# A change to a kernel

A Trainium2 kernel in Tile. Each change is traced through the code before it is run; then its result is given, and at the end why.

## The inputs

From the reference program:

~~~python
D_MODEL = 1024
BATCH = 1
SEQ = 1024
DEPTH = 1
CHUNK = 64
Q_BLOCK = 128
GMLP_BLOCK = 128
A_GROUPS = 4
A_GDIM = 64
A_WIDTH = A_GROUPS * A_GDIM
B_HEADS = 4
B_QK_DIM = 64
B_V_DIM = 2 * B_QK_DIM
B_WIDTH = B_HEADS * B_V_DIM
C_HEADS = 4
C_HEAD_DIM = 64
C_WIDTH = C_HEADS * C_HEAD_DIM
IDX_HEADS = 8
IDX_DIM = 32
TOPK_MAX = 256
MIX_WIDTH = A_WIDTH + B_WIDTH + C_WIDTH
FFN_HIDDEN = -(-8 * D_MODEL // (3 * 256)) * 256
OFF_A_U = 0
OFF_A_V = OFF_A_U + A_WIDTH
OFF_B_Q = OFF_A_V + A_WIDTH
OFF_B_K = OFF_B_Q + B_HEADS * 2 * B_QK_DIM
OFF_B_V = OFF_B_K + B_HEADS * 2 * B_QK_DIM
OFF_C_Q = OFF_B_V + B_WIDTH
OFF_C_K = OFF_C_Q + C_WIDTH
OFF_C_V = OFF_C_K + C_WIDTH
OFF_I_Q = OFF_C_V + C_WIDTH
OFF_I_K = OFF_I_Q + IDX_HEADS * IDX_DIM
OFF_I_W = OFF_I_K + IDX_DIM
IN_WIDTH = OFF_I_W + IDX_HEADS
DEEPNORM_ALPHA = (2 * DEPTH) ** 0.25
DEEPNORM_BETA = (8 * DEPTH) ** -0.25
LN_EPS = 1e-5
kernel_name = 'hybrid_gmlp_diffattn_dsa_deepnorm'
_drawn_inputs = setup_inputs
def setup_inputs(seed: int = 0) -> dict:
    key = jax.random.key(seed)
    ks = jax.random.split(key, 20)
    f32 = jnp.float32
    nrm = lambda k, shape: jax.random.normal(k, shape, dtype=f32)
    return {
        'x': nrm(ks[0], (BATCH, SEQ, D_MODEL)),
        'w_in': nrm(ks[1], (DEPTH, D_MODEL, IN_WIDTH)) * D_MODEL ** -0.5,
        'gmlp_w_s': nrm(ks[2], (DEPTH, A_GROUPS, GMLP_BLOCK, GMLP_BLOCK)) * GMLP_BLOCK ** -0.5,
        'gmlp_b_s': 1.0 + 0.1 * nrm(ks[3], (DEPTH, A_GROUPS, GMLP_BLOCK)),
        'gmlp_ln_g': 1.0 + 0.05 * nrm(ks[4], (DEPTH, A_GROUPS, A_GDIM)),
        'gmlp_ln_b': 0.02 * nrm(ks[5], (DEPTH, A_GROUPS, A_GDIM)),
        'lam_q1': 0.1 * nrm(ks[6], (DEPTH, B_QK_DIM)),
        'lam_k1': 0.1 * nrm(ks[7], (DEPTH, B_QK_DIM)),
        'lam_q2': 0.1 * nrm(ks[8], (DEPTH, B_QK_DIM)),
        'lam_k2': 0.1 * nrm(ks[9], (DEPTH, B_QK_DIM)),
        'diff_subln_g': 1.0 + 0.05 * nrm(ks[10], (DEPTH, B_V_DIM)),
        'w_out': nrm(ks[11], (DEPTH, MIX_WIDTH, D_MODEL)) * MIX_WIDTH ** -0.5 * DEEPNORM_BETA,
        'ln1_g': 1.0 + 0.05 * nrm(ks[12], (DEPTH, D_MODEL)),
        'ln1_b': 0.02 * nrm(ks[13], (DEPTH, D_MODEL)),
        'w_gu': nrm(ks[14], (DEPTH, D_MODEL, 2 * FFN_HIDDEN)) * D_MODEL ** -0.5,
        'w_down': nrm(ks[15], (DEPTH, FFN_HIDDEN, D_MODEL)) * FFN_HIDDEN ** -0.5 * DEEPNORM_BETA,
        'ln2_g': 1.0 + 0.05 * nrm(ks[16], (DEPTH, D_MODEL)),
        'ln2_b': 0.02 * nrm(ks[17], (DEPTH, D_MODEL)),
    }
def setup_inputs(seed=0):
    import zlib
    import numpy as np
    out = dict(_drawn_inputs(seed))
    spreads = {}
    factors = {'gmlp_b_s': 3.781,
     'gmlp_ln_g': 8.0,
     'gmlp_ln_b': 37.243,
     'lam_q1': 200.0,
     'lam_k1': 2.678,
     'lam_k2': 200.0,
     'diff_subln_g': 3.55,
     'ln2_b': 2.881}
    for name, (base, spread) in spreads.items():
        noise = np.random.default_rng([zlib.crc32(name.encode()), seed]).standard_normal(out[name].shape)
        drawn = base * np.exp(spread * noise) if base else spread * noise
        out[name] = jnp.asarray(drawn.astype(out[name].dtype))
    for name, factor in factors.items():
        out[name] = (out[name] * factor).astype(out[name].dtype)
    return out
~~~

## The kernel

This version passes the check below.

~~~python
import math
from contextlib import ExitStack
import concourse.bass as bass
import concourse.tile as tile
from concourse import mybir
from concourse.masks import make_identity
from concourse._compat import with_exitstack
F32 = mybir.dt.float32
F32R = mybir.dt.float32r
BF16 = mybir.dt.bfloat16
I32 = mybir.dt.int32
AF = mybir.ActivationFunctionType
OP = mybir.AluOpType
AX = mybir.AxisListType
P = 128
S = 1024
DM = 1024
NT = S // P
KC = DM // P
FF = 2816
NF = FF // P
G = 2
B_Q, B_K, B_V = 512, 1024, 1536
C_Q, C_K, C_V = 2048, 2304, 2560
I_Q, I_K, I_W = 2816, 3072, 3104
IN_W = 3112
NH = 4
SLOPES = [2.0 ** (-2.0 * (h + 1)) for h in range(NH)]
TOPK = 256
ALPHA = 2.0 ** 0.25
LAM_INIT = 0.8 - 0.6 * math.exp(0.0)
EPS = 1e-5
BIG = 3.0e38
GC = math.sqrt(2.0 / math.pi)
SEL_BLOCKS = [2, 3, 4, 5, 6, 7]
def pieces(n):
    r = []
    o = 0
    while o < n:
        w = min(512, n - o)
        r.append((o, max(w, 256)))
        o += w
    return r
@with_exitstack
def trunk(
    ctx: ExitStack,
    tc: tile.TileContext,
    x, w_in, w_s, b_s, a_g, a_b, lq1, lk1, lq2, lk2, sub_g,
    w_out, ln1_g, ln1_b, w_gu, w_down, ln2_g, ln2_b, out,
):
    nc = tc.nc
    x2 = x[0]
    win = w_in[0].rearrange("(k p) e -> p k e", p=P)
    wout = w_out[0].rearrange("(k p) d -> p k d", p=P)
    wgu = w_gu[0].rearrange("(k p) f -> p k f", p=P)
    wdn = w_down[0]
    pool = ctx.enter_context(tc.tile_pool(name="pool", bufs=1))
    psum = ctx.enter_context(tc.tile_pool(name="psum", bufs=2, space=bass.MemoryType.PSUM))
    dram = ctx.enter_context(tc.tile_pool(name="dram", bufs=1, space=bass.MemoryType.DRAM))
    def tl(tag, bufs, name, shape=(P, 1024), dt=F32):
        return pool.tile(list(shape), dt, tag=tag, bufs=bufs, name=name)
    def st(name, shape=(P, 1024), dt=F32R):
        return tl("st", 12, name, shape, dt)
    def pp(name, shape=(P, 1024), dt=F32):
        return tl("p", 4, name, shape, dt)
    def vt(name, shape=(P, 4, 256)):
        return tl("v", 3, name, shape)
    def big(name):
        return tl("big", 4, name, (P, KC, 512), F32R)
    def small(name, w=1, dt=F32, bufs=5):
        return pool.tile([P, w], dt, tag=f"s_{name}", bufs=bufs, name=name)
    def ps_mm(name):
        return psum.tile([P, 512], F32, tag="mm", bufs=2, name=name)
    def ps_tr(name):
        return psum.tile([P, 512], F32, tag="tr", bufs=2, name=name)
    def ps_qk(name):
        return psum.tile([P, 512], F32, tag="qk", bufs=3, name=name)
    def ps_av(name):
        return psum.tile([P, 512], F32, tag="av", bufs=1, name=name)
    def f(ap):
        return ap.bitcast(F32)
    V, A, GP = nc.vector, nc.scalar, nc.gpsimd
    def sub(eng, o, a, b):
        eng.tensor_tensor(o, a, b, OP.subtract)
    def rawload(src, name, shape):
        raw = tl("raw", 2, f"raw_{name}", shape)
        nc.sync.dma_start(raw, src)
        return raw
    def wsplit(raw, name, shape, lo_eng, hi=None, lo=None):
        if hi is None:
            hi = tl("hi", 3, f"hi_{name}", shape, F32R)
            lo = tl("lo", 3, f"lo_{name}", shape, F32R)
        if lo_eng is GP:
            GP.tensor_scalar(hi, raw, 1.0, 1.0, op0=OP.mult, op1=OP.mult)
        else:
            A.activation(hi, raw, AF.Copy)
        sub(lo_eng, lo, raw, f(hi))
        return hi, lo
    def wload(src, name, shape, lo_eng, hi=None, lo=None):
        return wsplit(rawload(src, name, shape), name, shape, lo_eng, hi, lo)
    def mm3(ps, lh, ll, rh, rl, first, last):
        nc.tensor.matmul(ps, lh, rh, start=first, stop=False)
        nc.tensor.matmul(ps, lh, rl, start=False, stop=False)
        nc.tensor.matmul(ps, ll, rh, start=False, stop=last)
    def row_bcast(vec, n):
        return bass.AP(tensor=vec.tensor, offset=vec.offset, ap=[[0, P], [1, n]])
    ident = pool.tile([P, P], F32, name="ident")
    make_identity(nc, ident)
    mhalf = pool.tile([P, 8], F32, name="mhalf")
    V.memset(mhalf, -0.5)
    def rsqrt(o, var, eps, w, pre=None):
        t = small(f"rv{w}", w)
        if pre is None:
            V.tensor_scalar(t, var, eps, None, op0=OP.add)
        else:
            V.tensor_scalar(t, var, pre, eps, op0=OP.mult, op1=OP.add)
        GP.tensor_tensor(o, t, mhalf[:, 0:w], OP.pow)
    xTh = [big(f"xTh{i}") for i in range(2)]
    xTl = [big(f"xTl{i}") for i in range(2)]
    def transpose_split(src, th, tl_, col, wide=False):
        for q in range(0, KC, 4):
            ps = (ps_qk if wide else ps_tr)("pst")
            for j in range(4):
                nc.tensor.transpose(ps[:, j * P:(j + 1) * P], src[:, (q + j) * P:(q + j + 1) * P], ident)
            v = ps.rearrange("p (a b) -> p a b", a=4)
            o = th[:, q:q + 4, col:col + P]
            A.activation(o, v, AF.Copy)
            sub(V, tl_[:, q:q + 4, col:col + P], v, f(o))
    MK = 72
    xr = []
    for t in range(NT):
        xr.append(st(f"x_{t}", dt=F32))
        nc.sync.dma_start(xr[t], x2[t * P:(t + 1) * P, :])
        if t == 3:
            riq = [rawload(win[:, :, I_Q:I_Q + P], "iq0", [P, KC, P])]
            rk = tl("raw", 2, "raw_ik", (P, KC, MK))
            nc.sync.dma_start(rk[:, :, 0:32], win[:, :, I_K:I_K + 32])
            nc.sync.dma_start(rk[:, :, 32:72], win[:, :, I_K:I_K + 40])
    for t in range(NT):
        transpose_split(xr[t], xTh[t // 4], xTl[t // 4], (t % 4) * P, t % 2 == 0)
    dist = tl("dist", 1, "dist")
    di = pp("di", dt=I32)
    GP.iota(di, pattern=[[-1, S]], base=896, channel_multiplier=1)
    dn = pp("dn")
    V.tensor_copy(dist, di)
    V.tensor_scalar(dn, dist, -1.0, None, op0=OP.mult)
    V.tensor_tensor(dist, dist, dn, OP.min)
    V.memset(dist[0:64, 960:1024], -BIG)
    def proj_t(wh, wl, m, half, w0=0, w=512):
        ps = ps_mm("psp")
        for k in range(KC):
            mm3(ps[0:m, w0:w0 + w], wh[:, k, 0:m], wl[:, k, 0:m],
                xTh[half][:, k, w0:w0 + w], xTl[half][:, k, w0:w0 + w], k == 0, k == KC - 1)
        return ps
    ikh, ikl = wsplit(rk, "ik", [P, KC, MK], GP)
    kst = st("kst")
    iwT = pp("iwT", (8, S))
    for half in range(2):
        ps = proj_t(ikh, ikl, MK, half)
        sl = slice(half * 512, half * 512 + 512)
        A.activation(kst[0:64, sl], ps[0:64], AF.Copy)
        sub(V, kst[64:128, sl], ps[0:64], f(kst[0:64, sl]))
        V.tensor_scalar(iwT[:, sl], ps[64:72], 0.0625, None, op0=OP.mult)
    iw = pool.tile([P, NT, 8], F32, name="iw")
    pw = ps_tr("psw")
    for t in range(NT):
        nc.tensor.transpose(pw[:, t * 8:(t + 1) * 8], iwT[:, t * P:(t + 1) * P], ident[0:8, 0:8])
    V.tensor_copy(iw, pw[:, 0:64].rearrange("p (a b) -> p a b", a=NT))
    qst = []
    for c in range(2):
        if c == 1:
            riq.append(rawload(win[:, :, I_Q + P:I_Q + 2 * P], "iq1", [P, KC, P]))
        wh, wl = wsplit(riq[c], f"iq{c}", [P, KC, P], GP)
        hq = st(f"hq{c}", (P, 768))
        lq = st(f"lq{c}", (P, 768))
        for half, w0, w in ((0, 256, 256), (1, 0, 512)):
            ps = proj_t(wh, wl, P, half, w0, w)
            o = half * 512 + w0 - 256
            A.activation(hq[:, o:o + w], ps[:, w0:w0 + w], AF.Copy)
            sub(V, lq[:, o:o + w], ps[:, w0:w0 + w], f(hq[:, o:o + w]))
        for j in range(4):
            q = st(f"qst{c}_{j}", (P, 768))
            for r in range(4):
                srct = hq if r % 2 == 0 else lq
                nc.sync.dma_start(f(q[32 * r:32 * r + 32, :]), f(srct[32 * j:32 * j + 32, :]))
            qst.append(q)
    lamv = []
    for nm, (a, b) in enumerate(((lq1, lk1), (lq2, lk2))):
        ta = pp("la", (P, 64))
        tb = pp("lb", (P, 64))
        nc.sync.dma_start(ta, row_bcast(a, 64))
        nc.sync.dma_start(tb, row_bcast(b, 64))
        V.tensor_tensor(ta, ta, tb, OP.mult)
        r = small(f"lr{nm}", 1, bufs=1)
        V.tensor_reduce(out=r, in_=ta, axis=AX.X, op=OP.add)
        A.activation(r, r, AF.Exp)
        lamv.append(r)
    neglam = small("neglam", 1, bufs=1)
    sub(V, neglam, lamv[1], lamv[0])
    V.tensor_scalar(neglam, neglam, LAM_INIT, None, op0=OP.subtract)
    subg = pool.tile([P, P], F32, name="subg")
    nc.sync.dma_start(subg, row_bcast(sub_g, P))
    V.tensor_scalar(subg, subg, 1.0 - LAM_INIT, None, op0=OP.mult)
    def proj_n(col, evac):
        ws = [wload(win[:, g * 4:(g + 1) * 4, col:col + 256], f"n{col}_{g}", [P, 4, 256], GP) for g in range(2)]
        yield
        for t in range(0, NT, 2):
            ps = ps_mm("psn")
            for r in range(2):
                sl = slice((t % 4 + r) * P, (t % 4 + r) * P + P)
                o = ps[:, 256 * r:256 * r + 256]
                for k in range(KC):
                    wh, wl = ws[k // 4]
                    mm3(o, xTh[t // 4][:, k, sl], xTl[t // 4][:, k, sl],
                        wh[:, k % 4], wl[:, k % 4], k == 0, k == KC - 1)
            evac(t, ps)
            yield
    def values(col, name, tiles):
        def ev(t, ps):
            v = ps.rearrange("p (a b) -> p a b", a=2)
            for m in range(2):
                if t == 0:
                    tiles.append(vt(f"{name}{m}", (P, NT, P)))
                A.activation(tiles[m][:, t:t + 2], v[:, :, m * P:m * P + P], AF.Copy)
        return proj_n(col, ev)
    mixd = [dram.tile([P, DM], F32, name=f"mixd{i}") for i in range(NT)]
    x1d = [dram.tile([P, DM], F32, name=f"x1d{i}") for i in range(NT)]
    sc_all = tl("sc", 1, "sc_all", (P, 4224))
    SC = {}
    o = 0
    for i in SEL_BLOCKS:
        SC[i] = sc_all[:, o:o + P * (i + 1)]
        o += P * (i + 1)
    def index():
      for i in SEL_BLOCKS:
        n = P * (i + 1)
        for h in range(8):
            r = pp("rl")
            for o, w in pieces(n):
                ps = ps_qk("psi")
                nc.tensor.matmul(ps[:, 0:w], qst[h][:, (i - 2) * P:(i - 1) * P], kst[:, o:o + w], start=True, stop=True)
                w = min(w, n - o)
                A.activation(r[:, o:o + w], ps[:, 0:w], AF.Relu)
            wcol = iw[:, i, h:h + 1]
            if h == 0:
                GP.tensor_scalar(SC[i], r[:, 0:n], wcol, 1.0, op0=OP.mult, op1=OP.mult)
            elif h == 1:
                GP.tensor_scalar(r[:, 0:n], r[:, 0:n], wcol, 1.0, op0=OP.mult, op1=OP.mult)
                GP.tensor_tensor(SC[i], SC[i], r[:, 0:n], OP.add)
            else:
                V.scalar_tensor_tensor(SC[i], r[:, 0:n], wcol, SC[i], op0=OP.mult, op1=OP.add)
            if h == 7:
                V.memset(SC[i][0:64, n - 64:n], -BIG)
            yield
    def gmlp():
        wsr = pp("wsr", (P, 4, P))
        nc.sync.dma_start(wsr, w_s[0].rearrange("g t s -> t g s"))
        gm = st("gm", dt=F32)
        wst = gm[:, 0:512].rearrange("p (g c) -> p g c", g=4)
        pt = ps_tr("psg")
        for g in range(4):
            nc.tensor.transpose(pt[:, g * P:(g + 1) * P], wsr[:, g], ident)
        V.tensor_copy(wst, pt.rearrange("p (a b) -> p a b", a=4))
        V.memset(wst[64:128, :, 0:64], 0.0)
        ga = gm[:, 512:1024].rearrange("p (g c) -> p g c", g=2)
        nc.sync.dma_start(ga[:, 0], row_bcast(a_g, 256))
        nc.sync.dma_start(ga[:, 1], row_bcast(a_b, 256))
        bs = small("bs", 4, bufs=1)
        with nc.allow_non_contiguous_dma("bias columns"):
            nc.sync.dma_start(bs, b_s[0].rearrange("g t -> t g"))
        def gelu2(ps):
            tt = st("g1", (P, 2, 512), F32)
            t0, t1 = tt[:, 0], tt[:, 1]
            A.activation(t0, ps, AF.Copy)
            A.activation(t1, t0, AF.Square)
            V.tensor_scalar(t1, t1, 0.044715 * GC, GC, op0=OP.mult, op1=OP.add)
            V.tensor_tensor(t1, t1, t0, OP.mult)
            A.activation(t1, t1, AF.Tanh)
            V.scalar_tensor_tensor(t1, t1, 1.0, t0, op0=OP.add, op1=OP.mult)
            return t0, t1
        sgs = [st(f"sg{q}", (P, 2, 512), F32) for q in range(2)]
        def q8(ap):
            return ap.rearrange("p (g c) -> p g c", g=8)
        def ev_v(t, ps):
            t0, t1 = gelu2(ps)
            mu = small("gmu", 8, bufs=2)
            va = small("gva", 8, bufs=2)
            rs = small("grs", 8, bufs=2)
            V.tensor_reduce(out=mu, in_=q8(t1), axis=AX.X, op=OP.add)
            V.tensor_scalar(mu, mu, 1.0 / 64, None, op0=OP.mult)
            V.tensor_tensor(q8(t1), q8(t1), mu[:, :, None].to_broadcast([P, 8, 64]), OP.subtract)
            A.activation(t0, t1, AF.Square)
            V.tensor_reduce(out=va, in_=q8(t0), axis=AX.X, op=OP.add)
            rsqrt(rs, va, 4.0 * EPS, 8, pre=1.0 / 64)
            V.tensor_tensor(q8(t1), q8(t1), rs[:, :, None].to_broadcast([P, 8, 64]), OP.mult)
            t2 = t1.rearrange("p (r c) -> p r c", r=2)
            GP.tensor_tensor(t2, t2, ga[:, 0:1].to_broadcast([P, 2, 256]), OP.mult)
            GP.tensor_tensor(t2, t2, ga[:, 1:2].to_broadcast([P, 2, 256]), OP.add)
            sg = ps_tr("sg")
            for r in range(2):
                for g in range(4):
                    o = 256 * r + 64 * g
                    nc.tensor.matmul(sg[:, o:o + 64], wst[:, g], t1[:, o:o + 64], start=True, stop=True)
            sd = sgs[t // 4][:, (t // 2) % 2]
            b4 = bs[:, None, :, None].to_broadcast([P, 2, 4, 64])
            V.tensor_tensor(sd.rearrange("p (r g c) -> p r g c", r=2, g=4), sg.rearrange("p (r g c) -> p r g c", r=2, g=4), b4, OP.add)
        gv = proj_n(256, ev_v)
        def ev_u(t, ps):
            t0, t1 = gelu2(ps)
            V.scalar_tensor_tensor(t1, t1, 0.5, sgs[t // 4][:, (t // 2) % 2], op0=OP.mult, op1=OP.mult)
            for r in range(2):
                nc.sync.dma_start(mixd[t + r][:, 0:256], t1[:, 256 * r:256 * r + 256])
        return gv, proj_n(0, ev_u)
    ACT_B = [5, 6, 7]
    DVE_B = [2, 3, 4]
    NB = 3
    keys = {}
    for e in "da":
        keys[e] = pool.tile([P, NB], I32, name=f"key_{e}")
        V.memset(keys[e], 0)
    lim = pool.tile([P, NB], F32, name="lim")
    for j, i in enumerate(ACT_B):
        V.memset(lim[:, j:j + 1], 2.0 * (TOPK - 0.25) - P * (i + 1))
    junk_d = pool.tile([P, P * (DVE_B[-1] + 1)], BF16, name="junk_d")
    junk_a = pool.tile([P, S], BF16, name="junk_a")
    def as_float(dst, k):
        t = small("bt", NB, I32, 2)
        V.tensor_scalar(t, k, 31, 0x7FFFFFFF, op0=OP.arith_shift_right, op1=OP.bitwise_and)
        V.scalar_tensor_tensor(dst, k, -1, t, op0=OP.bitwise_xor, op1=OP.bitwise_xor)
    zero = pool.tile([P, NB], I32, name="zero")
    V.memset(zero, 0)
    flips = {}
    def bisect(b, e):
        key = keys[e]
        cnt = small(f"cnt_{e}", NB, F32, 2)
        fl = small(f"fl_{e}", NB, I32, 2)
        if b == 31:
            cf = zero
        else:
            cf = small(f"cf_{e}", NB, I32, 2)
            V.scalar_tensor_tensor(cf, key, 1 << b, flips[e], op0=OP.bitwise_or, op1=OP.bitwise_xor)
        if e == "d":
            for j, i in enumerate(DVE_B):
                V.tensor_scalar(junk_d[:, 0:P * (i + 1)], SC[i], f(cf)[:, j:j + 1], None,
                                op0=OP.is_ge, op1=OP.add, accum_out=cnt[:, j:j + 1])
            V.tensor_scalar(fl, cnt, TOPK - 0.25, None, op0=OP.is_ge)
        else:
            for j, i in enumerate(ACT_B):
                A.activation(junk_a[:, 0:P * (i + 1)], SC[i], AF.Sign, bias=f(cf)[:, j:j + 1], accum_out=cnt[:, j:j + 1])
            V.tensor_tensor(fl, cnt, lim, OP.is_ge)
        V.scalar_tensor_tensor(key, fl, b, key, op0=OP.logical_shift_left, op1=OP.bitwise_or)
        if b == 31:
            m = pool.tile([P, NB], I32, name=f"flip_{e}")
            V.tensor_scalar(m, key, 31, 0x7FFFFFFF, op0=OP.arith_shift_right, op1=OP.bitwise_and)
            V.tensor_scalar(m, m, -1 if e == "d" else 0x7FFFFFFF, None, op0=OP.bitwise_xor)
            flips[e] = m
    def settle():
        key = keys["a"]
        lo = small("nlo", NB, I32, 1)
        hi = small("nhi", NB, I32, 1)
        ca = small("nca", NB, I32, 1)
        V.tensor_scalar(lo, key, 0xFFFF, None, op0=OP.bitwise_and)
        V.tensor_scalar(lo, lo, 1, None, op0=OP.add)
        V.tensor_scalar(hi, key, 16, 0xFFFF, op0=OP.logical_shift_right, op1=OP.bitwise_and)
        V.tensor_scalar(ca, lo, 16, None, op0=OP.logical_shift_right)
        V.tensor_tensor(hi, hi, ca, OP.add)
        V.tensor_scalar(lo, lo, 0xFFFF, None, op0=OP.bitwise_and)
        nxt = small("nxt", NB, I32, 1)
        V.scalar_tensor_tensor(nxt, hi, 16, lo, op0=OP.logical_shift_left, op1=OP.bitwise_or)
        cf = small("ncf", NB, I32, 1)
        as_float(cf, nxt)
        cnt = small("ncnt", NB, F32, 1)
        for j, i in enumerate(ACT_B):
            junk = pp("junk", dt=F32)
            V.tensor_scalar(junk[:, 0:P * (i + 1)], SC[i], f(cf)[:, j:j + 1], None,
                            op0=OP.is_ge, op1=OP.add, accum_out=cnt[:, j:j + 1])
        fl = small("nfl", NB, I32, 1)
        V.tensor_scalar(fl, cnt, TOPK - 0.25, None, op0=OP.is_ge)
        V.copy_predicated(key, fl, nxt)
    thrs = {}
    def select(i):
        e = "d" if i in DVE_B else "a"
        j = (DVE_B if e == "d" else ACT_B).index(i)
        if e not in thrs:
            thrs[e] = pool.tile([P, NB], I32, name=f"thr_{e}")
            as_float(thrs[e], keys[e])
        n = P * (i + 1)
        th = f(thrs[e])[:, j:j + 1]
        eq = pp("eq")[:, 0:n]
        cum = pp("cum")[:, 0:n]
        nj = small("need", bufs=2)
        V.tensor_scalar(eq, SC[i], th, None, op0=OP.is_gt, op1=OP.add, accum_out=nj)
        V.tensor_scalar(nj, nj, -1.0, float(TOPK), op0=OP.mult, op1=OP.add)
        V.tensor_scalar(eq, SC[i], th, None, op0=OP.is_equal)
        V.tensor_tensor_scan(cum, eq, eq, 0.0, OP.add, OP.bypass)
        V.scalar_tensor_tensor(eq, cum, nj, eq, op0=OP.is_gt, op1=OP.mult)
        V.scalar_tensor_tensor(eq, SC[i], th, eq, op0=OP.is_lt, op1=OP.add)
        V.scalar_tensor_tensor(SC[i], eq, -BIG, dist[:, S - n:S], op0=OP.mult, op1=OP.min)
    def q_stacks(col, scales, name, res):
        wh, wl = wload(win[:, :, col:col + P], name, [P, KC, P], GP)
        yield
        q0 = st(f"{name}_0")
        q1 = st(f"{name}_1")
        res += [q0, q1]
        for half in range(2):
            ps = proj_t(wh, wl, P, half)
            sl = slice(half * 512, half * 512 + 512)
            A.activation(q0[0:64, sl], ps[0:64], AF.Copy, scale=scales[0])
            A.activation(q1[64:128, sl], ps[64:128], AF.Copy, scale=scales[1])
            V.scalar_tensor_tensor(q0[64:128, sl], ps[0:64], scales[0], f(q0[0:64, sl]), op0=OP.mult, op1=OP.subtract)
            V.scalar_tensor_tensor(q1[0:64, sl], ps[64:128], scales[1], f(q1[64:128, sl]), op0=OP.mult, op1=OP.subtract)
            yield
    def k_stacks(col, name, rh, rl):
        wh, wl = wload(win[:, :, col:col + P], name, [P, KC, P], GP)
        yield
        kh = [st(f"{name}_h{m}") for m in range(2)]
        kl = [st(f"{name}_l{m}") for m in range(2)]
        rh += kh
        rl += kl
        for half in range(2):
            ps = proj_t(wh, wl, P, half)
            sl = slice(half * 512, half * 512 + 512)
            for m in range(2):
                a = slice(64 * m, 64 * m + 64)
                b = slice(64 - 64 * m, 128 - 64 * m)
                A.activation(kh[m][a, sl], ps[a], AF.Copy)
                sub(V, kl[m][a, sl], ps[a], f(kh[m][a, sl]))
                nc.sync.dma_start(f(kh[m][b, sl]), f(kh[m][a, sl]))
                nc.sync.dma_start(f(kl[m][b, sl]), f(kl[m][a, sl]))
            yield
    def softmax(i, q, kh, kl, bias, slope):
        n = P * (i + 1)
        p = pp("p")
        nm = None
        sm = small("sm")
        for o, w in pieces(n):
            ps = ps_qk("psq")
            nc.tensor.matmul(ps[:, 0:w], q[:, i * P:(i + 1) * P], kh[:, o:o + w], start=True, stop=False)
            nc.tensor.matmul(ps[:, 0:w], q[:, i * P:(i + 1) * P], kl[:, o:o + w], start=False, stop=True)
            w = min(w, n - o)
            prev = BIG if nm is None else nm
            nm = small(f"nm{o}")
            V.tensor_tensor_reduce(out=p[:, o:o + w], in0=ps[:, 0:w], in1=bias[:, o:o + w], scale=-slope, scalar=prev,
                                   op0=OP.add, op1=OP.min, accum_out=nm)
        A.activation(p[:, 0:n], p[:, 0:n], AF.Exp, bias=nm, scale=-1.0, accum_out=sm)
        return p, sm
    def attend(i, a, vsl, ps):
        nk = i + 1
        for j0 in range(0, nk, 4):
            jn = min(4, nk - j0)
            pt = ps_tr("psa")
            for j in range(jn):
                nc.tensor.transpose(pt[:, j * P:(j + 1) * P], a[:, (j0 + j) * P:(j0 + j + 1) * P], ident)
            at = tl("at", 3, "at", (P, 512))
            A.activation(at[:, 0:jn * P], pt[:, 0:jn * P], AF.Copy)
            for j in range(jn):
                nc.tensor.matmul(ps, at[:, j * P:(j + 1) * P], vsl(j0 + j), start=(j0 + j == 0), stop=(j0 + j == nk - 1))
    def diff_unit(h, i, qs, kh, kl, vb):
        n = P * (i + 1)
        bias = dist[:, S - n:S]
        p1, s1 = softmax(i, qs[0], kh[0], kl[0], bias, SLOPES[h])
        p2, s2 = softmax(i, qs[1], kh[1], kl[1], bias, SLOPES[h])
        r1, r2 = small("r1"), small("r2")
        V.reciprocal(r2, s2)
        V.scalar_tensor_tensor(r2, s1, neglam, r2, op0=OP.mult, op1=OP.mult)
        V.scalar_tensor_tensor(p1[:, 0:n], p2[:, 0:n], r2, p1[:, 0:n], op0=OP.mult, op1=OP.add)
        V.reciprocal(r1, s1)
        ps = ps_av("pso")
        attend(i, p1, lambda j: vb[:, j], ps[:, 0:P])
        ss = small("ss")
        A.activation(junk_a[:, 0:P], ps[:, 0:P], AF.Square, scale=r1, accum_out=ss)
        rs = small("rs")
        rsqrt(rs, ss, EPS, 1, pre=1.0 / P)
        V.tensor_tensor(rs, rs, r1, OP.mult)
        ob = tl("o", 2, "ob", (P, P))
        V.scalar_tensor_tensor(ob, ps[:, 0:P], rs, subg, op0=OP.mult, op1=OP.mult)
        nc.sync.dma_start(mixd[i][:, 256 + h * P:256 + (h + 1) * P], ob)
    bits = list(range(31, -1, -1))
    def bisect_steps(n):
        for _ in range(min(n, len(bits))):
            b = bits.pop(0)
            bisect(b, "a")
            bisect(b, "d")
            if not bits:
                settle()
    def run(gen, n=100):
        for _ in range(n):
            if next(gen, 0) == 0:
                break
    def stream(gens):
        gens = list(gens)
        for j, g in enumerate(gens):
            if j == 0:
                run(g, 1)
            k = 0
            for _ in g:
                k += 1
                if k == 1 and j + 1 < len(gens):
                    run(gens[j + 1], 1)
                yield
    def heads(qcol, kcol, scales, name):
        r = ([], [], [])
        return r, [q_stacks(qcol, scales, f"{name}q", r[0]), k_stacks(kcol, f"{name}k", r[1], r[2])]
    vb, vc = [[], []], []
    v01, v23, vcg = values(B_V, "vb0", vb[0]), values(B_V + 256, "vb2", vb[1]), values(C_V, "vc", vc)
    hb, gb = zip(*[heads(B_Q + h * P, B_K + h * P, [0.125 / SLOPES[h]] * 2, f"b{h}") for h in range(NH)])
    hc, gc = zip(*[heads(C_Q + c * P, C_K + c * P, [0.125 / SLOPES[2 * c], 0.125 / SLOPES[2 * c + 1]], f"c{c}")
                   for c in range(2)])
    ix = index()
    fill = stream([v01, *gb[0], *gb[1], *gb[2], v23, *gb[3], vcg, *gc[0]])
    for q in range(6):
        run(ix, 8)
        run(fill, 1)
    nfill = [6, 8, 4, 8]
    nstep = [10, 12, 7, 3]
    for h in range(NH):
        qs, kh, kl = hb[h]
        if h == 0:
            run(fill, 2)
            nfill[0] -= 2
        for i in range(NT):
            diff_unit(h, i, qs, kh, kl, vb[h // 2][h % 2])
            run(fill, nfill[h] * (i + 1) // NT - nfill[h] * i // NT)
            bisect_steps(nstep[h] * (i + 1) // NT - nstep[h] * i // NT)
            if h == 3 and i in (5, 6):
                select(i - 3)
    gv, gu = gmlp()
    fill = stream([gv, gu, *gc[1]])
    def dsa_pair(c, i):
        n = P * (i + 1)
        bias = SC[i] if i in SC else dist[:, S - n:S]
        oc = tl("o", 2, "oc", (P, P))
        q, kh, kl = hc[c]
        ps = ps_av("psc")
        for m in range(2):
            h = 2 * c + m
            p, r = softmax(i, q[m], kh[m], kl[m], bias, SLOPES[h])
            V.reciprocal(r, r)
            hs = slice(64 * m, 64 * m + 64)
            attend(i, p, lambda j: vc[c][:, j, hs], ps[:, hs])
            V.tensor_scalar(oc[:, hs], ps[:, hs], r, None, op0=OP.mult)
        nc.sync.dma_start(mixd[i][:, 768 + c * P:768 + (c + 1) * P], oc)
    def layer_norm(z, gt, bt, eps, add_eng, parts=1):
        stt = small("lst", 12, bufs=2)
        mv = small("lmv", 2, bufs=2)
        for q in range(2):
            V.bn_stats(stt[:, 6 * q:6 * q + 6], z[:, 512 * q:512 * q + 512])
        V.bn_aggr(mv, stt)
        rs = small("lrs", 1, bufs=2)
        rsqrt(rs, mv[:, 1:2], eps, 1)
        nb = small("lnb", 1, bufs=2)
        V.scalar_tensor_tensor(nb, mv[:, 0:1], -1.0, rs, op0=OP.mult, op1=OP.mult)
        w = DM // parts
        for q in range(parts):
            sl = slice(q * w, q * w + w)
            A.activation(z[:, sl], z[:, sl], AF.Identity, bias=nb, scale=rs)
            V.tensor_tensor(z[:, sl], z[:, sl], gt[:, sl], OP.mult)
            add_eng.tensor_tensor(z[:, sl], z[:, sl], bt[:, sl], OP.add)
            yield sl
    def load_gb(g, b, name, alloc):
        gt = alloc(f"{name}g")
        bt = alloc(f"{name}b")
        nc.sync.dma_start(gt, row_bcast(g, DM))
        nc.sync.dma_start(bt, row_bcast(b, DM))
        return gt, bt
    zs, ms = [None] * NT, [None] * NT
    wo = [[], []]
    x1Th, x1Tl = [None] * 2, [None] * 2
    def mix_in(t):
        mx = tl("raw", 2, "mx")
        nc.sync.dma_start(mx, mixd[t])
        nh, nl, shp = f"mTh{t}", f"mTl{t}", (P, KC, P)
        if t == 4:
            ms[t] = st(nh, shp), st(nl, shp)
        elif t == 3:
            ms[t] = pp(nh, shp, F32R), pp(nl, shp, F32R)
        else:
            ms[t] = tl("hi", 3, nh, shp, F32R), tl("lo", 3, nl, shp, F32R)
        transpose_split(mx, *ms[t], 0)
    def z_in(t):
        zs[t] = vt("z0", (P, DM)) if t == 0 else st(f"z{t}", dt=F32) if t < 3 else pp("z3") if t == 3 else zb[:, t - 4]
        A.dma_start(zs[t], x2[t * P:(t + 1) * P, :])
    def out_half(t, d):
        mh, ml = ms[t]
        ps = ps_mm("psz")
        for k in range(KC):
            wh, wl = wo[d][k // 2]
            mm3(ps, mh[:, k], ml[:, k], wh[:, k % 2], wl[:, k % 2], k == 0, k == KC - 1)
        zz = zs[t][:, d * 512:(d + 1) * 512]
        V.scalar_tensor_tensor(zz, zz, ALPHA, ps, op0=OP.mult, op1=OP.add)
    def finish1(t):
        run(layer_norm(zs[t], g1t, b1t, EPS, V))
        nc.sync.dma_start(x1d[t], zs[t])
        transpose_split(zs[t], x1Th[t // 4], x1Tl[t // 4], (t % 4) * P)
    for i in range(NT):
        dsa_pair(0, i)
        if i <= 3:
            select(i + 4)
        run(fill, 12 * (i + 1) // NT - 12 * i // NT)
    run(fill)
    x1Th[0], x1Tl[0] = big("x1Th0"), big("x1Tl0")
    w0h, w0l = big("wo0h"), big("wo0l")
    for g in range(4):
        sl = slice(2 * g, 2 * g + 2)
        wo[0].append(wload(wout[:, sl, 0:512], f"wo0_{g}", [P, 2, 512], GP, w0h[:, sl], w0l[:, sl]))
    for i in range(NT):
        dsa_pair(1, i)
        if 4 <= i <= 6:
            mix_in(i - 4)
            z_in(i - 4)
            out_half(i - 4, 0)
    g1t, b1t = load_gb(ln1_g, ln1_b, "ln1", lambda n: vt(n, (P, DM)))
    mix_in(3)
    z_in(3)
    out_half(3, 0)
    for g in range(4):
        sl = slice(2 * g, 2 * g + 2)
        wo[1].append(wload(wout[:, sl, 512:1024], f"wo1_{g}", [P, 2, 512], V,
                           st(f"wo1h_{g}", (P, 2, 512)), st(f"wo1l_{g}", (P, 2, 512))))
    zb = tl("sc", 1, "zb", (P, 4, DM))
    for t in range(4):
        z_in(t + 4)
        out_half(t, 1)
        mix_in(t + 4)
        finish1(t)
    for t in range(4, 8):
        out_half(t, 0)
    x1Th[1], x1Tl[1] = big("x1Th1"), big("x1Tl1")
    for t in range(4, 8):
        out_half(t, 1)
        finish1(t)
    ya = tl("sc", 1, "ya", (P, 4, DM))
    ys = [ya[:, t] for t in range(4)] + [vt(f"y{t}", (P, DM)) for t in range(4, 7)] + [tl("dist", 1, "y7")]
    for t in range(NT):
        nc.sync.dma_start(ys[t], x1d[t])
    def ffn_up(c):
        gh, gl = wload(wgu[:, :, c * P:(c + 1) * P], f"wg{c}", [P, KC, P], V)
        uh, ul = wload(wgu[:, :, FF + c * P:FF + (c + 1) * P], f"wu{c}", [P, KC, P], V)
        t = pp("silu")
        h = st("gh")
        l = st("gl")
        for half in range(2):
            hs = slice(half * 512, half * 512 + 512)
            pg = ps_qk("pg")
            for k in range(KC):
                mm3(pg, gh[:, k], gl[:, k], x1Th[half][:, k], x1Tl[half][:, k], k == 0, k == KC - 1)
            pu = ps_qk("pu")
            for k in range(KC):
                mm3(pu, uh[:, k], ul[:, k], x1Th[half][:, k], x1Tl[half][:, k], k == 0, k == KC - 1)
            th = t[:, hs]
            A.activation(th, pg, AF.Tanh, scale=0.5)
            V.scalar_tensor_tensor(th, th, 1.0, pg, op0=OP.add, op1=OP.mult)
            V.tensor_tensor(th, th, pu, OP.mult)
            A.activation(h[:, hs], th, AF.Copy)
            sub(V, l[:, hs], th, f(h[:, hs]))
        return h, l
    groups = [2] * 9 + [4]
    c0 = 0
    for g, gn in enumerate(groups):
        last = g == len(groups) - 1
        hs = [ffn_up(c0 + c) for c in range(gn)]
        if last:
            g2t, b2t = load_gb(ln2_g, ln2_b, "ln2", pp)
        ws = []
        for c in range(gn):
            src = wdn[(c0 + c) * P:(c0 + c + 1) * P, :]
            if last:
                ws.append(wload(src, f"wd{g}_{c}", [P, DM], V, st(f"wdh{c}"), st(f"wdl{c}")) if c % 2 else wload(src, f"wd{g}_{c}", [P, DM], V))
            else:
                ws.append(wload(src, f"wd{g}_{c}", [P, DM], V))
        c0 += gn
        for t in range(NT):
            sl = slice(t * P, t * P + P)
            for d in range(2):
                ps = (ps_mm if d == 0 else ps_tr)("psd")
                ds_ = slice(d * 512, d * 512 + 512)
                for c in range(gn):
                    mm3(ps, hs[c][0][:, sl], hs[c][1][:, sl], ws[c][0][:, ds_], ws[c][1][:, ds_], c == 0, c == gn - 1)
                if g == 0:
                    V.scalar_tensor_tensor(ys[t][:, ds_], ys[t][:, ds_], 2.0 * ALPHA, ps, op0=OP.mult, op1=OP.add)
                else:
                    V.tensor_tensor(ys[t][:, ds_], ys[t][:, ds_], ps, OP.add)
            if last:
                end = t == NT - 1
                for cs in layer_norm(ys[t], g2t, b2t, 4.0 * EPS, V if end else GP, 2 if end else 1):
                    nc.sync.dma_start(out[0, t * P:(t + 1) * P, cs], ys[t][:, cs])
_INS = ['x', 'w_in', 'gmlp_w_s', 'gmlp_b_s', 'gmlp_ln_g', 'gmlp_ln_b', 'lam_q1', 'lam_k1', 'lam_q2', 'lam_k2',
        'diff_subln_g', 'w_out', 'ln1_g', 'ln1_b', 'w_gu', 'w_down', 'ln2_g', 'ln2_b']
_OUTS = [((1, S, DM), 'float32')]
def kernel(**inputs):
    import numpy as _np
    import concourse.bacc as _bacc
    import concourse.tile as _tile
    from concourse import mybir as _mybir
    from concourse.bass_utils import run_bass_kernel_spmd as _run
    nc = _bacc.Bacc("TRN2", target_bir_lowering=False, num_devices=1)
    arrays, args = {}, []
    for name in _INS:
        a = _np.ascontiguousarray(inputs[name])
        arrays[f"in_{name}_dram"] = a
        args.append(nc.dram_tensor(f"in_{name}_dram", a.shape, _mybir.dt.from_np(a.dtype), kind="ExternalInput").ap())
    for i, (shape, dtype) in enumerate(_OUTS):
        dt = _mybir.dt.from_np(_np.dtype(dtype))
        args.append(nc.dram_tensor(f"out_{i}_dram", shape, dt, kind="ExternalOutput").ap())
    with _tile.TileContext(nc) as tc:
        trunk(tc, *args)
    r = _run(nc, [arrays], core_ids=[0])
    return r.results[0]["out_0_dram"]
~~~

## The check

Each version is built for the chip and then run in the instruction-level simulator with its race detector on. The run must end, and the outputs must be finite and agree with the reference within bounds. A version can fail by a data race, a semaphore race, a deadlock, NaN or inf, wrong values, a read of memory that it has not written, or a refusal by the build. The simulator fills memory that was never written with NaN and refuses most reads of bytes that still belong to an earlier tile. Tile gives a tile its slot at its first write; tiles of one tag take their slots in the order in which the code first writes them, while other ready work may be reordered; a deadlock over slots is found when the kernel is built. The race detector takes semaphore waits and drains, with what follows from them, as order. Queue order serves between TensorE's matmuls and transposes, except in the row-tile case below; on another engine it does not order a compute instruction's write after an earlier compute instruction's read, whatever the distance. It also counts as data races, when nothing orders them, two engines on one PSUM bank and 32-partition quadrant, reads included; two matmuls from different row tiles of one tiling mode into one bank and quadrant; and two Pool instructions in which different Q7 cores both read or both write the same 16 partitions, the cores being counted from each operand's start partition. A wait on an engine's compute instruction covers its earlier compute instructions. Most reads of SBUF or PSUM bytes last written under another tensor's name are refused, padding included.

## Change 1, to the kernel above

~~~diff
--- before.py
+++ after.py
@@ -60,9 +60,9 @@
     def tl(tag, bufs, name, shape=(P, 1024), dt=F32):
         return pool.tile(list(shape), dt, tag=tag, bufs=bufs, name=name)
     def st(name, shape=(P, 1024), dt=F32R):
-        return tl("st", 12, name, shape, dt)
+        return tl("st", 11, name, shape, dt)
     def pp(name, shape=(P, 1024), dt=F32):
-        return tl("p", 4, name, shape, dt)
+        return tl("p", 5, name, shape, dt)
     def vt(name, shape=(P, 4, 256)):
         return tl("v", 3, name, shape)
     def big(name):
@@ -171,8 +171,8 @@
         if c == 1:
             riq.append(rawload(win[:, :, I_Q + P:I_Q + 2 * P], "iq1", [P, KC, P]))
         wh, wl = wsplit(riq[c], f"iq{c}", [P, KC, P], GP)
-        hq = st(f"hq{c}", (P, 768))
-        lq = st(f"lq{c}", (P, 768))
+        hq = pp(f"hq{c}", (P, 768), F32R)
+        lq = pp(f"lq{c}", (P, 768), F32R)
         for half, w0, w in ((0, 256, 256), (1, 0, 512)):
             ps = proj_t(wh, wl, P, half, w0, w)
             o = half * 512 + w0 - 256
@@ -231,27 +231,24 @@
     for i in SEL_BLOCKS:
         SC[i] = sc_all[:, o:o + P * (i + 1)]
         o += P * (i + 1)
-    def index():
-      for i in SEL_BLOCKS:
-        n = P * (i + 1)
-        for h in range(8):
-            r = pp("rl")
-            for o, w in pieces(n):
-                ps = ps_qk("psi")
-                nc.tensor.matmul(ps[:, 0:w], qst[h][:, (i - 2) * P:(i - 1) * P], kst[:, o:o + w], start=True, stop=True)
-                w = min(w, n - o)
-                A.activation(r[:, o:o + w], ps[:, 0:w], AF.Relu)
-            wcol = iw[:, i, h:h + 1]
-            if h == 0:
-                GP.tensor_scalar(SC[i], r[:, 0:n], wcol, 1.0, op0=OP.mult, op1=OP.mult)
-            elif h == 1:
-                GP.tensor_scalar(r[:, 0:n], r[:, 0:n], wcol, 1.0, op0=OP.mult, op1=OP.mult)
-                GP.tensor_tensor(SC[i], SC[i], r[:, 0:n], OP.add)
-            else:
-                V.scalar_tensor_tensor(SC[i], r[:, 0:n], wcol, SC[i], op0=OP.mult, op1=OP.add)
-            if h == 7:
-                V.memset(SC[i][0:64, n - 64:n], -BIG)
-            yield
+    def index(heads_):
+        for h in heads_:
+            for i in SEL_BLOCKS:
+                n = P * (i + 1)
+                r = pp("rl")
+                for o, w in pieces(n):
+                    ps = ps_qk("psi")
+                    nc.tensor.matmul(ps[:, 0:w], qst[h][:, (i - 2) * P:(i - 1) * P], kst[:, o:o + w], start=True, stop=True)
+                    w = min(w, n - o)
+                    A.activation(r[:, o:o + w], ps[:, 0:w], AF.Relu)
+                wcol = iw[:, i, h:h + 1]
+                if h == 0:
+                    V.tensor_scalar(SC[i], r[:, 0:n], wcol, None, op0=OP.mult)
+                else:
+                    V.scalar_tensor_tensor(SC[i], r[:, 0:n], wcol, SC[i], op0=OP.mult, op1=OP.add)
+                if h == 7:
+                    V.memset(SC[i][0:64, n - 64:n], -BIG)
+                yield
     def gmlp():
         wsr = pp("wsr", (P, 4, P))
         nc.sync.dma_start(wsr, w_s[0].rearrange("g t s -> t g s"))
@@ -414,9 +411,9 @@
         wh, wl = wload(win[:, :, col:col + P], name, [P, KC, P], GP)
         yield
         kh = [st(f"{name}_h{m}") for m in range(2)]
-        kl = [st(f"{name}_l{m}") for m in range(2)]
+        kl = st(f"{name}_l")
         rh += kh
-        rl += kl
+        rl += [kl[0:64], kl[64:128]]
         for half in range(2):
             ps = proj_t(wh, wl, P, half)
             sl = slice(half * 512, half * 512 + 512)
@@ -424,11 +421,10 @@
                 a = slice(64 * m, 64 * m + 64)
                 b = slice(64 - 64 * m, 128 - 64 * m)
                 A.activation(kh[m][a, sl], ps[a], AF.Copy)
-                sub(V, kl[m][a, sl], ps[a], f(kh[m][a, sl]))
+                sub(V, kl[a, sl], ps[a], f(kh[m][a, sl]))
                 nc.sync.dma_start(f(kh[m][b, sl]), f(kh[m][a, sl]))
-                nc.sync.dma_start(f(kl[m][b, sl]), f(kl[m][a, sl]))
             yield
-    def softmax(i, q, kh, kl, bias, slope):
+    def softmax(i, m, q, kh, kl, bias, slope):
         n = P * (i + 1)
         p = pp("p")
         nm = None
@@ -436,7 +432,7 @@
         for o, w in pieces(n):
             ps = ps_qk("psq")
             nc.tensor.matmul(ps[:, 0:w], q[:, i * P:(i + 1) * P], kh[:, o:o + w], start=True, stop=False)
-            nc.tensor.matmul(ps[:, 0:w], q[:, i * P:(i + 1) * P], kl[:, o:o + w], start=False, stop=True)
+            nc.tensor.matmul(ps[:, 0:w], q[64 * m:64 * m + 64, i * P:(i + 1) * P], kl[:, o:o + w], start=False, stop=True)
             w = min(w, n - o)
             prev = BIG if nm is None else nm
             nm = small(f"nm{o}")
@@ -458,8 +454,8 @@
     def diff_unit(h, i, qs, kh, kl, vb):
         n = P * (i + 1)
         bias = dist[:, S - n:S]
-        p1, s1 = softmax(i, qs[0], kh[0], kl[0], bias, SLOPES[h])
-        p2, s2 = softmax(i, qs[1], kh[1], kl[1], bias, SLOPES[h])
+        p1, s1 = softmax(i, 0, qs[0], kh[0], kl[0], bias, SLOPES[h])
+        p2, s2 = softmax(i, 1, qs[1], kh[1], kl[1], bias, SLOPES[h])
         r1, r2 = small("r1"), small("r2")
         V.reciprocal(r2, s2)
         V.scalar_tensor_tensor(r2, s1, neglam, r2, op0=OP.mult, op1=OP.mult)
@@ -506,7 +502,7 @@
     hb, gb = zip(*[heads(B_Q + h * P, B_K + h * P, [0.125 / SLOPES[h]] * 2, f"b{h}") for h in range(NH)])
     hc, gc = zip(*[heads(C_Q + c * P, C_K + c * P, [0.125 / SLOPES[2 * c], 0.125 / SLOPES[2 * c + 1]], f"c{c}")
                    for c in range(2)])
-    ix = index()
+    ix = index(range(8))
     fill = stream([v01, *gb[0], *gb[1], *gb[2], v23, *gb[3], vcg, *gc[0]])
     for q in range(6):
         run(ix, 8)
@@ -534,7 +530,7 @@
         ps = ps_av("psc")
         for m in range(2):
             h = 2 * c + m
-            p, r = softmax(i, q[m], kh[m], kl[m], bias, SLOPES[h])
+            p, r = softmax(i, m, q[m], kh[m], kl[m], bias, SLOPES[h])
             V.reciprocal(r, r)
             hs = slice(64 * m, 64 * m + 64)
             attend(i, p, lambda j: vc[c][:, j, hs], ps[:, hs])
@@ -570,9 +566,7 @@
         mx = tl("raw", 2, "mx")
         nc.sync.dma_start(mx, mixd[t])
         nh, nl, shp = f"mTh{t}", f"mTl{t}", (P, KC, P)
-        if t == 4:
-            ms[t] = st(nh, shp), st(nl, shp)
-        elif t == 3:
+        if t in (3, 4):
             ms[t] = pp(nh, shp, F32R), pp(nl, shp, F32R)
         else:
             ms[t] = tl("hi", 3, nh, shp, F32R), tl("lo", 3, nl, shp, F32R)
@@ -665,7 +659,8 @@
         for c in range(gn):
             src = wdn[(c0 + c) * P:(c0 + c + 1) * P, :]
             if last:
-                ws.append(wload(src, f"wd{g}_{c}", [P, DM], V, st(f"wdh{c}"), st(f"wdl{c}")) if c % 2 else wload(src, f"wd{g}_{c}", [P, DM], V))
+                loc = {1: st, 3: pp}.get(c)
+                ws.append(wload(src, f"wd{g}_{c}", [P, DM], V, loc(f"wdh{c}", dt=F32R), loc(f"wdl{c}", dt=F32R)) if loc else wload(src, f"wd{g}_{c}", [P, DM], V))
             else:
                 ws.append(wload(src, f"wd{g}_{c}", [P, DM], V))
         c0 += gn
~~~

### Trace

1. Hunks in order.
- Helpers: tag "st" drops from 12 to 11 slots and "p" rises from 4 to 5.
- `hq`, `lq` move from "st" to "p" with `F32R`.
- `index` becomes head-major and takes `heads_`; head 0 and head 1 work moves from Pool to Vector.
- `k_stacks`: one `kl` tile, halves returned as `[kl[0:64], kl[64:128]]`; the DMA copies of `kl` are gone.
- `softmax` gains `m`; its second matmul uses `q[64 * m:64 * m + 64, ...]`, so K is 64.
- `diff_unit`, `dsa_pair` pass `m`; `ix = index(range(8))`.
- `mix_in(4)` moves to "p".
- Last FFN group: c=1 weights in "st", c=3 weights in "p".

2. SBUF space. The largest "st" tile is 1024 four-byte columns, 4096 bytes; (P,2,512) and (P,8,128) are the same. The largest "p" tile is 4096 bytes too. One slot less and one more gives net growth 0 bytes.

3. Early "st" slots. x_0..x_7 take 8, `kst` is the ninth, qst0_0 and qst0_1 fill slots 10 and 11, and later `qst` tiles take slots of x tiles, whose last readers are the transposes earlier in the code. Afterwards `kst` and 8 `qst` tiles make 9.

4. Early "p" slots. `di`, `dn`, `iwT` end before the next needs: `iwT` is last read by the `pw` transposes. Then hq0, lq0, hq1, lq1 are at most 4 of 5, read last by the DMAs into `q`. Are all 768 columns written? Half 0 writes o=0..255, half 1 has o=512+0-256=256 and writes 256..767. Yes. `f(srct[...])` reads them under the same tensor name.

5. Index loop. 8 heads times 6 blocks is 48 yields; the driver does 6 times `run(ix, 8)`, also 48. First trip: h=0, i=2, n=384, pieces (0,384); the matmul reads `qst[0][:, 0:128]`. A middle trip: h=4, i=5, n=768, pieces (0,512),(512,256), `qst[4][:, 384:512]`. Last: h=7, i=7, n=1024, `qst[7][:, 640:768]`, then the memset of columns 960..1023 on partitions 0..63. Is each SC block initialised before being accumulated? Head 0 visits all six blocks before head 1 starts, by `V.tensor_scalar(SC[i], r[:, 0:n], wcol, None, op0=OP.mult)`. The order of summation per block remains head 0 to 7, and the mask follows head 7. Operands: `wcol` is a [P,1] fp32 scalar in SBUF, r and SC are in SBUF, legal for Vector. Tile places the waits of Act to Vector and of Vector in place.

6. Fill steps against "st". `stream` yields 4 for v01, 2 for the q of a head, 2 for its k. The sixth `run(fill, 1)` ends at b0q half 1. The fifth writes b0q_0, b0q_1 after 40 index steps: 9+2=11 even if no `qst` were released, and heads 0 to 5 are already past. Then `run(fill, 2)` writes 3 k tiles after all index work. Each head is 5 tiles now (q0, q1, kh0, kl, kh1). Head 0 with 4 steps writes b1: 10 live. Head 1 with 8: b2 and v23, 10. Head 2 with 4: b3, 10. Head 3 with 8: vcg and c0, 10. All are within 11.

7. Gated MLP phase. Live: c0's 5, `gm`, two `sgs`, making 8, and 3 slots for `g1`, which is consumed within each evacuation. Fill totals 4+4+2+2=12; c1's first write is step 9, after the gu steps, so `gm` and `sgs` have no later reader. c0 and c1 make 10.

8. Output phase. During `dsa_pair(1, i)`, z1 and z2 join c1's 5. After it c1 is dead: z1, z2 and 8 `wo1` tiles make 10. "p": mTh3, mTl3, z3 are 3; `mix_in(4)` in trip t=0 adds 2, while mT3 waits for `out_half(3, 1)` in trip 3. That is 5 of 5. Does anything else in that span write a "p" tile? `layer_norm`, `transpose_split`, `out_half` and `z_in(4..7)` (which use `zb`) do not. `softmax` p tiles all come before. So the exact fit has no cycle.

9. FFN. Groups of 2 hold 4 gh/gl tiles. The last group holds 8, and wdh1, wdl1 make 10 of 11. "p" holds ln2g, ln2b, wdh3, wdl3: 4 of 5, after the silu tiles. c=0 and c=2 take 2 of 3 in "hi" and "lo". The helpers accept `dt=F32R`, and the default shape is (P,1024), equal to [P,DM].

10. The key halves. `sub(V, kl[a, sl], ps[a], f(kh[m][a, sl]))`: m=0 writes partitions 0..63, m=1 64..127, both column halves, so the whole tile is written before use. Vector has one PSUM input and one SBUF input on the same quadrants. Does the product still hold? q0 has hi at 0..63 and lo at 64..127; q1 has hi at 64..127. The slice `q[64 * m:64 * m + 64]` is hi for both m. The first matmul still gives (hi+lo)·kh because `kh[m][b]` is still copied by DMA. The second gives hi·kl; only lo·kl is dropped, the same second-order term that `mm3` drops. The error is of the order of fp32 rounding. The large `lam_q1` factors scale the mixture, which is then normalised, so they do not amplify this term specially.

11. Operand legality. Both q and kl start at partition 64 for m=1, matching row tile 64; the Trainium skill's TensorE page allows starts 0/32/64/96. w is at least 256 and stays in the 1024 columns: for n=640 the second piece is (512,256). The output is 128 partitions, up to one bank.

12. Row tiles in one bank. Does the K=64 matmul at row 64 race with the K=128 matmul before it into the same `ps`? The check names different row tiles of one tiling mode; the first uses the whole 128-row array, the second a 64-row mode, so the modes differ and program order covers the pair. Between m=0 at row 0 and m=1 at row 64, both in 64-row mode, a `ps_qk` bank is reused only after `V.tensor_tensor_reduce` has read it, which itself waited for the earlier K=64 matmul; the new tile's first matmul waits for that read. No unordered pair remains. Accumulation: start on the first clears the bank's bits and sets its columns, and the second covers the same 128 partitions and w columns, so it adds, as the Trainium skill's PSUM page describes.

13. Removed waits. The dropped DMAs of `kl` took their waits with them; the remaining reader of `kl` depends only on the Vector writes, tracked by tile. The removed Pool ops are replaced by Vector ops that write the same `SC[i]`, tracked by tile.

14. Weighing. No fault was met. The riskiest new access is the K=64 matmul at row 64 in the bank of a K=128 matmul; it is closed by the differing tiling mode and by the Vector read before bank reuse. Next is the exact fit of 5 "p" tiles in step 8. The forecast is a pass, with some doubt left for the row-tile rule.

Verdict before the run: it passes the check (chance of passing: 84 in 100).

### Result

The version passed the check.

## Why change 1 passed

A near version deadlocked:

~~~text
DeadlockException: Deadlock detected!
Tile mTl4_6344 (needed by I-6351, InstTensorTensor from kernel.py::85) is waiting for a slot of tag 'st' of pool 'pool' (bufs=11); all of that tag's slots are held by mTh4_6343, wo1h_0_6293, wo1h_1_6298, wo1h_2_6303, wo1h_3_6308, wo1l_0_6294, wo1l_1_6299, wo1l_2_6304, wo1l_3_6309, z1_6019, z2_6138.
Tile pst_6374 (needed by I-6375, InstMatmult from kernel.py::125) is waiting for a slot of tag 'tr' of pool 'psum' (bufs=2); all of that tag's slots are held by pst_6345, pst_6352.
Tile ya_6936 (needed by I-6941, InstDMACopy from kernel.py::632) is waiting for a slot of tag 'sc' of pool 'pool' (bufs=1); all of that tag's slots are held by zb_6313.
[cut]
~~~

From that version to this one (the hunks that bear on the fault; 5 others are left out):

~~~diff
--- before.py
+++ after.py
@@ -64,5 +63,5 @@
         return tl("st", 11, name, shape, dt)
     def pp(name, shape=(P, 1024), dt=F32):
-        return tl("p", 6, name, shape, dt)
+        return tl("p", 5, name, shape, dt)
     def vt(name, shape=(P, 4, 256)):
         return tl("v", 3, name, shape)
@@ -565,13 +564,11 @@
     x1Th, x1Tl = [None] * 2, [None] * 2
     def mix_in(t):
-        mx = tl("lo", LO, "mx")
+        mx = tl("raw", 2, "mx")
         nc.sync.dma_start(mx, mixd[t])
         nh, nl, shp = f"mTh{t}", f"mTl{t}", (P, KC, P)
-        if t == 4:
-            ms[t] = st(nh, shp), st(nl, shp)
-        elif t == 3:
+        if t in (3, 4):
             ms[t] = pp(nh, shp, F32R), pp(nl, shp, F32R)
         else:
-            ms[t] = tl("hi", 3, nh, shp, F32R), tl("lo", LO, nl, shp, F32R)
+            ms[t] = tl("hi", 3, nh, shp, F32R), tl("lo", 3, nl, shp, F32R)
         transpose_split(mx, *ms[t], 0)
     def z_in(t):
@@ -663,5 +660,6 @@
             src = wdn[(c0 + c) * P:(c0 + c + 1) * P, :]
             if last:
-                ws.append(wload(src, f"wd{g}_{c}", [P, DM], V, st(f"wdh{c}"), st(f"wdl{c}")) if c % 2 else wload(src, f"wd{g}_{c}", [P, DM], V))
+                loc = {1: st, 3: pp}.get(c)
+                ws.append(wload(src, f"wd{g}_{c}", [P, DM], V, loc(f"wdh{c}", dt=F32R), loc(f"wdl{c}", dt=F32R)) if loc else wload(src, f"wd{g}_{c}", [P, DM], V))
             else:
                 ws.append(wload(src, f"wd{g}_{c}", [P, DM], V))
~~~

The deciding tag is "st", cut from 12 slots to 11. At trip t=0 of the loop holding `mix_in(t + 4)`, eight `wo1` tiles plus z1 and z2 already hold 10.

The near version still ran `ms[t] = st(nh, shp), st(nl, shp)` for t=4. That makes 12, and the message lists exactly 11 holders: mTh4, four wo1h, four wo1l, z1, z2, with mTl4 waiting. z1 is freed only after `finish1(1)`. The transposes of `finish1(0)` wait for a "tr" bank, held by two `pst` tiles; I-6351, which must read one of them, is the instruction lacking mTl4's slot.

The deciding rule, from the code's counts and the message: a slot request must not need work that itself waits for it. Here `if t in (3, 4):` places mT4 in "p", where mTh3, mTl3, z3, mTh4 and mTl4 fill 5 of 5. No other "p" tile is first written before `finish1(3)` releases z3.

The last group has the same arithmetic: 8 gh/gl tiles plus four `wd` tiles would be 12, but `loc = {1: st, 3: pp}.get(c)` leaves 10 in "st" and 4 in "p". The printed part of the message does not reach that point, and that collision alone was not run. The original kernel fitted both cases with 12 slots.

The trace in hindsight. The forecast was right. Step 8 decided it: 10 "st" tiles after `wo1`, then mT3, z3 and mT4 as 5 of 5 in "p". The near version's holder list confirms those ten "st" names. Step 9's 10 of 11 and 4 of 5 also recount correctly, as do the 48 index yields and the 12 fill steps. The result settles for the checker the doubt of step 12, a K=64 matmul after a K=128 one in the same bank, and the accuracy without lo·kl in step 10. Neither was run on a chip. No step rested on left-out lines.

To carry over. When a change takes a slot from one tag and moves tiles to another, count both tags at every peak, and check that each release does not depend on instructions that themselves wait for the waiting first write. Here the peaks were the `mix_in(4)` trip and the last FFN group.
